# A change to a kernel

A Trainium2 kernel in raw Bass. Each change is traced through the code before it is run; then its result is given, and at the end why.

## The inputs

From the reference program:

~~~python
D_MODEL = 1024
BATCH = 1
SEQ = 256
DEPTH = 2
HEAD_DIM = 64
LRU_WIDTH = D_MODEL // 2
LRU_BLOCKS = LRU_WIDTH // HEAD_DIM
SB_HEADS = D_MODEL // 256
FOX_HEADS = D_MODEL // 256
SB_WIDTH = SB_HEADS * HEAD_DIM
FOX_WIDTH = FOX_HEADS * HEAD_DIM
D_MIX = LRU_WIDTH + SB_WIDTH + FOX_WIDTH
CONV_WIDTH = 4
LRU_C = 8.0
D_FF = 2816
Q_BLOCK = 128
N_SUB = 3
EPS = 1e-6
SPLIT_SIZES = (LRU_WIDTH, LRU_WIDTH,
               SB_WIDTH, SB_WIDTH, SB_WIDTH,
               FOX_WIDTH, FOX_WIDTH, FOX_WIDTH,
               FOX_HEADS)
N_IN = sum(SPLIT_SIZES)
SPLIT_POINTS = tuple(int(v) for v in np.cumsum(SPLIT_SIZES)[:-1])
CHUNK = 64
NEG_INF = -1e30
N_MIXERS = 4
GROUP_W = D_MODEL // N_MIXERS
D_MIX_2 = N_MIXERS * GROUP_W
POOL_WINDOWS = (2, 4, 8, 16)
N_POOL_GROUPS = len(POOL_WINDOWS)
POOL_GROUP = GROUP_W // N_POOL_GROUPS
CA_HEADS = GROUP_W // HEAD_DIM
CA_LEFT_CHUNKS = 8
CA_MAX_REL = 256
CA_REL_SIZE = CHUNK + CA_MAX_REL
SA_HEADS = GROUP_W // HEAD_DIM
def setup_inputs(seed=0):
    out = dict(first_inputs(seed))
    for name, value in second_inputs(seed + 1).items():
        if name != "x":
            out[name + "_2"] = value
    return out
def setup_inputs(seed=0):
    import zlib
    import numpy as np
    out = dict(_drawn_inputs(seed))
    spreads = {}
    factors = {'b_rgate': 8.0,
     'b_igate': 8.0,
     'g_mix_2': 3.311,
     'pool_scale_2': 4.66,
     'ca_rel_2': 2.877,
     'mla_g_cq_2': 8.0,
     'mla_g_ckv_2': 7.61,
     'g_group_2': 4.321,
     'g_ffn_2': 4.576}
    for name, (base, spread) in spreads.items():
        noise = np.random.default_rng([zlib.crc32(name.encode()), seed]).standard_normal(out[name].shape)
        drawn = base * np.exp(spread * noise) if base else spread * noise
        out[name] = jnp.asarray(drawn.astype(out[name].dtype))
    for name, factor in factors.items():
        out[name] = (out[name] * factor).astype(out[name].dtype)
    return out
~~~

## The kernel

This version passes the check below. Parts that the changes do not touch are left out, as marked.

~~~python
from contextlib import ExitStack
import numpy as np
import concourse.bass as bass
from concourse import mybir
F32 = mybir.dt.float32
F32R = mybir.dt.float32r
ALU = mybir.AluOpType
ACT = mybir.ActivationFunctionType
AX = mybir.AxisListType
D = 1024
S = 256
KD = 8
NF = 22
# ... lines 14 to 22 stand in the diff
LNEXP = "natural_log_exp_and_others"
def columns(spec):
    at, out = 0, {}
    for name, n in spec:
        out[name] = at
        at += n
    return out, at
# ... lines 30 to 41 left out
SUBS = [("ffn", 0, 0), ("mix1", 0, 1), ("ffn", 0, 2), ("ffn", 1, 0), ("mix1", 1, 1), ("ffn", 1, 2),
        ("mix2", 0, 0), ("ffn", 0, 1), ("mix2", 1, 0), ("ffn", 1, 1)]
NSUB = len(SUBS)
NTICK = {"ffn": 33, "mix1": 14, "mix2": 14}
FIRST_ADA = 8
ADA_N = (21, 3, 19, 19, 2, 18, 3, 20, 3, 4)
NADA = 120
FFN_AT = {n: j for j, n in enumerate(n for n in range(NSUB) if SUBS[n][0] == "ffn")}
ATT0 = {1: 0, 4: 2, 6: 4, 8: 10}
TR0 = {1: 0, 4: 3, 6: 6, 8: 15}
MIX_AT = {1: 0, 4: 1, 6: 2, 8: 3}
PROJ0 = {1: 0, 4: 10, 6: 20, 8: 30}
# ... lines 54 to 69 stand in the diff
        def sb(name, shape, dtype=F32):
            return ctx.enter_context(nc.sbuf_tensor(name, shape, dtype))
# ... lines 72 to 78 stand in the diff
        pad = sb("pad", [128, 16])
        WH = sb("WH", [128, NSPLIT, HALF], F32R)
        WL = sb("WL", [128, NSPLIT, HALF], F32R)
        WFH = sb("WFH", [128, 2, 32], F32R)
        WFL = sb("WFL", [128, 2, 32], F32R)
        SQ = sb("SQ", [128, KD, S])
        cn_at = nc.sbuf_base
        CN = sb("CN", [128, NCONST])
        identr, causalr, sbposr = (nc.alloc_sbuf_tensor_at(k + "r", [128, 128], F32R, offset=cn_at + 4 * CONST[k])
                                   for k in ("ident", "causal", "sbpos"))
        VC = sb("VC", [128, NVEC])
        MOD = sb("MOD", [128, 240])
        AB = sb("AB", [128, 96])
        SM_ = sb("SMALL", [128, 188])
        R = sb("R", [128, S])
        CB = sb("CB", [128, D])
        SCR_N = 22248
        scr_at = nc.sbuf_base
        SCR = sb("SCR", [128, SCR_N])
# ... lines 98 to 104 stand in the diff
        s_hi, s_lo, s_half = sem("s_hi"), sem("s_lo"), sem("s_half")
        s_cload, s_cb, s_mod, s_shift, s_modh = (sem("s_" + k) for k in ("cload", "cb", "mod", "shift", "modh"))
        s_astep, s_dstep = sem("s_astep"), sem("s_dstep")
        s_xr, s_xg, s_xgl, s_fss, s_frs, s_fa, s_fd = (sem("s_" + k) for k in ("xr", "xg", "xgl", "fss", "frs", "fa", "fd"))
        s_xt, s_x0, s_sq, s_ss, s_r = sem("s_xt"), sem("s_x0"), sem("s_sq"), sem("s_ss"), sem("s_r")
        s_xn, s_hh, s_hl = sem("s_xn"), sem("s_hh"), sem("s_hl")
        s_ab, s_yh, s_yl, s_psum, s_free, s_early = (sem("s_" + k) for k in ("ab", "yh", "yl", "psum", "free", "early"))
        s_pstep, s_lamr = sem("s_pstep"), sem("s_lamr")
        s_silu, s_glu, s_ah, s_al = sem("s_silu"), sem("s_glu"), sem("s_ah"), sem("s_al")
        s_op, s_x = sem("s_op"), sem("s_x")
        s_lam, s_lame, s_wfa, s_exact = sem("s_lam"), sem("s_lame"), sem("s_wfa"), sem("s_exact")
        s_prep, s_wfh, s_zero1, s_zero2 = sem("s_prep"), sem("s_wfh"), sem("s_zero1"), sem("s_zero2")
        s_proj = sem("s_proj")
        s_asc, s_amx, s_aex = sem("s_asc"), sem("s_amx"), sem("s_aex")
        s_atr, s_apt, s_apv = sem("s_atr"), sem("s_apt"), sem("s_apv")
        s_gnsq, s_gnss, s_gnr = sem("s_gnsq"), sem("s_gnss"), sem("s_gnr")
        s_gny, s_gnh, s_gnl = sem("s_gny"), sem("s_gnh"), sem("s_gnl")
        s_u, s_gate, s_gelusq, s_gelup, s_sig, s_lrut, s_lrue = (sem("s_" + k) for k in (
            "u", "gate", "gelusq", "gelup", "sig", "lrut", "lrue"))
        s_om, s_mult, s_ylru = sem("s_om"), sem("s_mult"), sem("s_ylru")
        s_wf, s_fabs, s_fln, s_F = sem("s_wf"), sem("s_fabs"), sem("s_fln"), sem("s_F")
        s_fxsq, s_fxss, s_fxr, s_fox = sem("s_fxsq"), sem("s_fxss"), sem("s_fxr"), sem("s_fox")
        s_z, s_zl, s_zs, s_cum, s_ze, s_spv, s_fsel = (sem("s_" + k) for k in ("z", "zl", "zs", "cum", "ze", "spv", "fsel"))
        s_tk, s_relu, s_wsum, s_sel = sem("s_tk"), sem("s_relu"), sem("s_wsum"), sem("s_sel")
        s_savt, s_sav, s_krp, s_gcq, s_msq, s_mss, s_mr, s_rq, s_mn, s_rope, s_qkr = (sem("s_" + k) for k in (
            "savt", "sav", "krp", "gcq", "msq", "mss", "mr", "rq", "mn", "rope", "qkr"))
        s_mq, s_mk, s_mv, s_mkv, s_mlamask, s_zcak = (sem("s_" + k) for k in ("mq", "mk", "mv", "mkv", "mlamask", "zcak"))
        s_pmix, s_poolmm = sem("s_pmix"), sem("s_poolmm")
        s_o, s_oss, s_od, s_ot, s_oh, s_ol = (sem("s_" + k) for k in ("o", "oss", "od", "ot", "oh", "ol"))
        s_op2, s_xp = sem("s_op2"), sem("s_xp")
# ... lines 135 to 149 left out
        units, UNIT0 = [], []
        for n, (kind, l, j) in enumerate(SUBS):
            UNIT0.append(len(units))
            if kind == "mix1":
                units += [(A[f"win{l}"][i], HALF) for i in range(8)] + [(A[f"winv{l}"][i], HALF) for i in range(2)]
                units += [(A[f"wout{l}"][i], HALF) for i in range(4)]
            elif kind == "mix2":
                units += [(A[f"win2_{l}"][i], HALF) for i in range(4)] + [(A[f"win2kv_{l}"], HALF // 2)]
                units += [(A[f"win2_{l}"][i], HALF) for i in (4, 5, 6)] + [(A[f"win2v_{l}"], HALF), (A[f"win2_{l}"][7], HALF)]
                units += [(A[f"wout2_{l}"][i], HALF) for i in range(4)]
            else:
# ... lines 161 to 182 stand in the diff
        class Scratch:
            at = 0
        def scr(n):
            a = Scratch.at
            Scratch.at += n
            assert Scratch.at <= SCR_N, Scratch.at
            return SCR[:, a:a + n]
        x_rows, xr_rows = (SCR[:, a:a + 2048].rearrange("p (t d) -> p t d", t=2) for a in (0, 2048))
        G6 = SCR[:, 2 * NF * S:2 * NF * S + 1536].rearrange("p (i s) -> p i s", i=6)
# ... lines 192 to 203 left out
        Scratch.at = max(Scratch.at, 2 * NF * S + 1536)
# ... lines 205 to 213 left out
        Scratch.at = SCR_N - 512
        JK = scr(256)
        DG = [scr(128) for _ in range(2)]
        Scratch.at = 0
# ... lines 218 to 242 left out
        Scratch.at = max(Scratch.at, 2 * NF * S + 1536)
# ... lines 244 to 247 left out
        TCA, TSA = [[v3(scr(1024), 4), v3(scr(512), 4)] for _ in range(2)]
        SW2 = scr(1792)
        PSR = scr(256)
        assert Scratch.at <= SCR_N - 512
        CAK = SQ[:, 0:4, :]
        OT = [SQ[:, 4 + i, :] for i in range(4)]
        XG = v3(SCR[:, 13000:15048], KD)
        OUT = SCR[:, 15200:17248].rearrange("p (t d) -> p t d", t=2)
# ... lines 256 to 261 stand in the diff
            n = 128 * (t + 1)
            return P2_SM[a % 2][:, 0:4 * n].rearrange("p (h k) -> p h k", h=4)
        def score_bank(n, b, t):
            w = 128 * (t + 1)
            return PS[:, b:b + t + 1, :].rearrange("p a s -> p (a s)").rearrange("p (h k) -> p h k", h=4)
        def depth_of(n):
            return NF if SUBS[n][0] == "ffn" else KD
        def down_half(n):
            return 2 * UNIT0[n + 1] - KD * depth_of(n) // 8
        def down_bank(n, c):
            return (4, 5, 0, 1, 2, 3, 4, 5)[c] if n + 1 < NSUB else (4, 5, 0, 1, 3, 4, 5, 3)[c]
# ... lines 273 to 284 left out
        def summed2(n, r, c):
            k, k0 = (len(ROUNDS[SUBS[n][0]][i]) for i in (r, 0))
            last = (k0 * KD if r else 0) + k * c + k - 1
            if last % 8 == 7:
                return s_half, down_half(n) + last // 8 + 1
            return s_op2, 8 * MIX_AT[n] + 4 * r + c // 2 + 1
        def out_banks(n, r):
            return ((0, 1, 4, 5) if SUBS[n][0] == "mix1" else (0, 1), (2, 3, 0, 1))[r]
        def out_bank2(n, r, c):
            banks = out_banks(n, r)
            return PS[:, banks[c % len(banks)], 0:256]
# ... lines 296 to 301 left out
        def gains_of(n):
            return f"gmix{SUBS[n][1]}" if SUBS[n][0] == "mix1" else f"ggroup{SUBS[n][1]}"
        block = ctx.enter_context(nc.Block())
        @block.sync
        def _(e):
            e.dma_start(VC[:, :], A["vecs"]).then_inc(s_vec, 16)
            e.dma_start(CN[:, FIRST:], A["consts"][:, FIRST:]).then_inc(s_const, 16)
            crow = A["crow"]
            def spread_c(v):
# ... lines 311 to 347 stand in the diff
                    e.wait_ge(done, g + 1)
                    e.dma_start(A["out"][128 * t:128 * t + 128, 512 * g:512 * g + 512],
                                OUT[:, t, 512 * g:512 * g + 512]).then_inc(s_out, 16)
            e.wait_ge(s_out, 64)
        @block.gpsimd
        def _(e):
# ... lines 354 to 362 left out
            for rows in (FQ[64:68, :, :], FK[96:100, :, :]):
                e.dma_start(rows.rearrange("p a s -> p (a s)"), A["onehead"]).then_inc(s_fsel, 16)
            def square_sums(m):
                for c in range(1, KD - 1):
# ... lines 367 to 369 left out
                    e.tensor_tensor(SQ[:, c, :], SQ[:, c - 1, :], SQ[:, c, :], ALU.add).then_inc(s_psum, 1)
            def softplus():
# ... lines 372 to 384 left out
                for m in (11, 9, 7, 5, 3, 1):
                    step(e.tensor_tensor(p_, p_, q_, ALU.mult))
                    step(ts(p_, p_, 1.0 / m, None, ALU.add))
                step(e.tensor_tensor(p_, p_, s_, ALU.mult))
                step(ts(p_, p_, 2.0, None, ALU.mult))
                step(e.tensor_tensor(p_, p_, z, ALU.add))
                for l in range(2):
                    ts(spl[:, 8 * l:8 * l + 4], p_[:, 4 * l:4 * l + 4], 8.0, None, ALU.mult)
                    ts(spl[:, 8 * l + 4:8 * l + 8], p_[:, 4 * l:4 * l + 4], -8.0, None, ALU.mult)
                    last = ts(SM_[:, 156 + l:157 + l], vec(f"gqk{l}"), 0.125, None, ALU.mult)
                last.then_inc(s_prep, 1)
# ... lines 396 to 405 stand in the diff
                    e.dma_start(SW2[:, 0:1536], A[f"mla{l}"]).then_inc(s_mlaw, 16)
                    e.dma_start(SW2[:, 1536:1792], A[f"poolw{l}"]).then_inc(s_poolw, 16)
                    row = A[f"pscale{l}"]
                    e.dma_start(PSR, bass.AP(tensor=row.tensor, offset=row.offset, ap=[[0, 128], [1, 256]])).then_inc(s_poolw, 16)
                    if l == 1:
                        e.wait_ge(s_asc, ATT0[6] + 6)
                    toeplitz(TCA, A[f"carel{l}"], s_toe_ca)
                    e.wait_ge(s_wsum, 2 * l + 2)
                    e.memset(CAK, 0.0).then_inc(s_zcak, 1)
                if n == 5:
# ... lines 416 to 420 left out
                    for i, buf in enumerate((QH, KH)):
                        e.dma_start(buf[96:99, :, :].rearrange("p a s -> p (a s)"), A["mlamask"][i]).then_inc(s_mlamask, 16)
# ... lines 423 to 426 left out
        def _(e):
            def mm(out, lhsT, rhs, start=True, stop=True, skip=False):
                return e.matmul(out, lhsT, rhs, start=start, stop=stop, skip_group_check=skip)
            def cols(i, n, out, first):
                wh, wl = (v3(w, KD) for w in half_of(i))
                e.wait_ge(s_hi, i + 1)
                if first:
                    if n > 0:
                        e.wait_ge(s_lo, i + 1)
# ... lines 436 to 440 left out
                    if n == 0:
                        e.wait_ge(s_lo, i + 1)
# ... lines 443 to 447 left out
                else:
# ... lines 449 to 451 left out
                    e.wait_ge(s_lo, i + 1)
# ... lines 453 to 462 left out
            def early(n, p, b):
                i = 2 * UNIT0[n] + p
                wh, wl = (v3(w, KD) for w in half_of(i))
                out = PS[:, b, 0:S + 2]
                if p == 0:
                    e.wait_ge(s_x, 8 * n - 3)
                e.wait_ge(s_hi, i + 1)
                if p == 3:
                    e.wait_ge(s_lo, i + 1)
                    for k in range(KD):
                        mm(out, wh[:, k, :], HH[:, k, 0:S + 2], start=k == 0, stop=False)
                        mm(out, wh[:, k, :], HL[:, k, 0:S + 2], start=False, stop=False)
                        mm(out, wl[:, k, :], HH[:, k, 0:S + 2], start=False, stop=k == KD - 1).then_inc(s_free if k < KD - 1 else s_half, 1)
# ... lines 476 to 482 left out
                e.wait_ge(s_lo, i + 1)
# ... lines 484 to 500 left out
            def tokens(n, u, b, freed, between):
                e.wait_ge(s_proj, PROJ0[n] + freed)
                for i in range(2):
                    h = 2 * UNIT0[n] + 2 * u + i
                    wh, wl = (v3(w, 4) for w in half_of(h))
                    e.wait_ge(s_hi, h + 1)
# ... lines 507 to 511 left out
                    e.wait_ge(s_lo, h + 1)
# ... lines 513 to 526 left out
            def out_round(n, r, between):
                ks, hr = ROUNDS[SUBS[n][0]][r], down_half(n) + r * len(ROUNDS[SUBS[n][0]][0])
                m8 = 8 * MIX_AT[n]
                for c in range(KD):
                    out = out_bank2(n, r, c)
                    if r == 0 and c >= len(out_banks(n, 0)):
                        e.wait_ge(s_xp, m8 + c + 1 - len(out_banks(n, 0)))
                    if r == 1 and c in (2, 3):
                        e.wait_ge(s_xp, m8 + c + 5)
                    if r == 1 and c >= 4:
                        e.wait_ge(s_x, 8 * n + c - 3)
                    for j, k in enumerate(ks):
                        i = len(ks) * c + j
                        h = hr + i // 8
                        wh, wl = (v3(w, KD) for w in half_of(h))
                        if i % 8 == 0:
                            e.wait_ge(s_hi, h + 1)
                        if c == 0 and SUBS[n][0] == "mix1" and k < 4:
                            e.wait_ge(s_gnl, 4 * SUBS[n][1] + k + 1)
# ... lines 546 to 549 left out
                        if i % 8 == 0:
                            e.wait_ge(s_lo, h + 1)
# ... lines 552 to 564 left out
            def token_sums(c):
                e.wait_ge(s_sq, 8 * NSUB - 8 + c + 1)
# ... lines 567 to 570 left out
            def out_proj(n, xh, xl, ready):
                kt = depth_of(n)
                h0 = down_half(n)
                for i in range(KD * kt):
                    c, k, g = i // kt, i % kt, i % 8
                    h = h0 + i // 8
                    wh, wl = (v3(w, KD) for w in half_of(h))
                    if g == 0:
                        e.wait_ge(s_hi, h + 1)
                    if k == 0 and chunk_ahead(n, c) >= 0:
                        e.wait_ge(s_x, 8 * n + chunk_ahead(n, c) + 1)
# ... lines 582 to 586 left out
                    if g == 0:
                        e.wait_ge(s_lo, h + 1)
# ... lines 589 to 602 left out
            def ffn(n):
                j = FFN_AT[n]
                for f in range(NF):
                    if f >= 5:
                        e.wait_ge(s_glu, NF * j + f - 4)
# ... lines 608 to 613 left out
                out_proj(n, lambda k: AH[:, k, :], lambda k: AL[:, k, :], lambda k: e.wait_ge(s_al, NF * j + k + 1))
# ... lines 615 to 740 left out
            def mixer2(n):
# ... lines 742 to 744 left out
                def latent(u, b, freed):
                    e.wait_ge(s_proj, p0 + freed)
                    out = PS[:, b, 0:256]
                    for i in range(2):
                        h = h0 + 2 * u + i
                        wh, wl = (v3(w, 4) for w in half_of(h))
                        e.wait_ge(s_hi, h + 1)
# ... lines 752 to 754 left out
                        e.wait_ge(s_lo, h + 1)
# ... lines 756 to 952 left out
        def _(e):
            count = {"step": 0, "half": 0}
# ... lines 955 to 959 left out
                e.preload_act_table_set(LNEXP)
            def hi_half(i):
                u = i // 2
# ... lines 963 to 972 stand in the diff
            def gained(m, c):
                e.wait_ge(s_x, 8 * m - 7 + c)
                if c == 0:
                    e.wait_ge(s_ab, m + 1)
                    shift = MOD[:, 24 * m:24 * m + 8].rearrange("p (k o) -> p k o", o=1).to_broadcast([128, KD, 2])
                    e.activation(HH[:, :, S:S + 2], shift, ACT.Copy)
                e.activation(HH[:, c, 0:S], X[:, c, :], ACT.Copy, scale=AB[:, 8 * m + c:8 * m + c + 1]).then_inc(s_yh, 1)
            def square(m, c):
                e.activation(SQ[:, c, :], X[:, c, :], ACT.Square).then_inc(s_sq, 1)
# ... lines 982 to 986 left out
            def normalised(m):
                for c in range(KD):
# ... lines 989 to 991 left out
                    else:
                        e.wait_ge(s_half, 2 * UNIT0[m] + 4)
                    e.activation(HH[:, c, 0:S], SQ[:, c, :], ACT.Identity, bias=MOD[:, 24 * m + c:24 * m + c + 1],
                                 scale=1.0).then_inc(s_hh, 1)
            def renewed(n, c):
                if c == KD - 1 and SUBS[n][0] == "ffn":
                    hi_half(2 * (UNIT0[n + 1] + 1))
                if n + 1 < NSUB:
# ... lines 1000 to 1007 stand in the diff
                for u in range(NTICK[SUBS[n][0]])[-depth_of(n) // 2:]:
                    if u > NF:
                        hi(UNIT0[n] + u + 1)
                    for c in ends_in(n, u - (NTICK[SUBS[n][0]] - depth_of(n) // 2)):
                        renewed(n, c)
            def ffn(n):
                j = FFN_AT[n]
                def rounded(f):
                    e.wait_ge(s_glu, NF * j + f + 1)
                    e.activation(AH[:, f, :], G6[:, 3 + f % 3, :], ACT.Copy).then_inc(s_ah, 1)
# ... lines 1018 to 1026 left out
                for f in range(2 if n > 0 else 0, NF):
# ... lines 1028 to 1035 left out
                    if n == 0 and f == 16:
                        e.wait_ge(s_const_rest, 16)
                        for exact, k in ((identr, "ident"), (causalr, "causal"), (sbposr, "sbpos")):
                            e.activation(exact[:, :], const(k), ACT.Copy).then_inc(s_exact, 1)
                    if f >= 3:
                        e.wait_ge(s_al, NF * j + f - 2)
                    e.wait_ge(s_half, 2 * (UNIT0[n] + f) + 2)
                    e.activation(G6[:, f % 3, :], PS[:, up_bank(f), 0:256], ACT.Silu).then_inc(s_silu, 1)
# ... lines 1044 to 1065 left out
            def tile_out(n, o):
                at, t = OTILES[SUBS[n][0]][o - OUT0[n]]
# ... lines 1068 to 1072 left out
            def mixer1(n):
# ... lines 1074 to 1076 left out
                def projected(u, out, b, scale=1.0):
                    e.wait_ge(s_half, h0 + 2 * u + 2)
                    e.activation(out, pair(b), ACT.Copy, scale=scale).then_inc(s_proj, 1)
# ... lines 1080 to 1102 left out
                def by_keys(r):
                    e.wait_ge(s_atr, r0 + r + 1)
                    e.activation(PT[:, r, :], PS[:, 6 + r % 2, :], ACT.Copy).then_inc(s_apt, 1)
# ... lines 1106 to 1171 left out
                for k in range(4):
                    e.wait_ge(s_gny, 4 * l + k + 1)
                    e.activation(YH[:, k, :], LG[:, k, :], ACT.Copy).then_inc(s_gnh, 1)
# ... lines 1175 to 1184 left out
                hi_half(2 * u0 + 24)
                tile_out(n, o0 + 2)
                hi_half(2 * u0 + 25)
                tile_out(n, o0 + 3)
# ... lines 1189 to 1196 stand in the diff
                a0, r0, p0, o0 = ATT0[n], TR0[n], PROJ0[n], OUT0[n]
                def landed_in(u):
                    e.wait_ge(s_half, h0 + 2 * u + 2)
                def projected(u, out, b, scale=1.0):
                    landed_in(u)
                    e.activation(out, pair(b), ACT.Copy, scale=scale).then_inc(s_proj, 1)
                def by_head(dst, b):
                    src = pair(b)
                    e.activation(dst[0:64, 0:4:2, :], src[0:64, :, :], ACT.Copy)
                    return e.activation(dst[0:64, 1:4:2, :], src[64:128, :, :], ACT.Copy)
# ... lines 1207 to 1213 left out
                def exponents2(a, t, scale, turns):
                    p3, s3, st = softmax2_of(a, t), score_bank(n, 2, t), stat[a % 2]
                    at = 4 if a < a0 + 2 else 0
# ... lines 1217 to 1222 left out
                def by_keys(r, kt, tiles):
                    e.wait_ge(s_atr, r + 1)
                    e.wait_ge(s_apv, tiles)
                    e.activation(PT2[:, kt, :], PS[:, 4 + r % 2, :], ACT.Copy).then_inc(s_apt, 1)
# ... lines 1227 to 1239 left out
                e.activation(SAK[64:128, 1, :], PS[0:64, 0, 0:256], ACT.Copy).then_inc(s_proj, 1)
# ... lines 1241 to 1250 left out
                e.activation(IW, v3(PS[:, 7, 0:256], 2)[:, :, 64:72], ACT.Copy, scale=float(8 ** -0.5 * 64 ** -0.5)).then_inc(s_sav, 1)
# ... lines 1252 to 1254 left out
                e.activation(CKV, PS[:, 0, 0:256], ACT.Copy).then_inc(s_proj, 1)
# ... lines 1256 to 1272 left out
                e.activation(MV, pair(7), ACT.Copy).then_inc(s_mkv, 1)
# ... lines 1274 to 1299 left out
                e.activation(CAK[64:128, 1:4:2, :], src[64:128, :, :], ACT.Copy).then_inc(s_proj, 1)
# ... lines 1301 to 1313 left out
                hi_half(2 * u0 + 24)
                tile_scale(n, o0 + 7)
                tile_out(n, o0 + 5)
                hi_half(2 * u0 + 25)
                tile_out(n, o0 + 6)
                tile_out(n, o0 + 7)
# ... lines 1320 to 1327 stand in the diff
            e.wait_ge(s_lam, 1)
            e.activation(SM_[:, 136:144], SM_[:, 128:136], ACT.Exp, scale=-1.0).then_inc(s_lame, 1)
            e.wait_ge(s_const, 16)
            e.wait_ge(s_xload, 16)
            for t in range(2):
                step(e.activation(xr_rows[:, t, :], x_rows[:, t, :], ACT.Square, accum_out=rs0[:, t:t + 1]))
            step(e.activation(rs0, rs0, ACT.Ln, bias=eps, scale=1.0 / D))
            step(e.activation(rs0, rs0, ACT.Exp, scale=-0.5))
            for t in range(2):
                e.activation(xr_rows[:, t, :], x_rows[:, t, :], ACT.Copy, scale=rs0[:, t:t + 1]).then_inc(s_xr, 1)
            for b in range(4):
                e.wait_ge(s_xt, b + 1)
                e.activation(X[:, 2 * b:2 * b + 2, :], pair(b), ACT.Copy).then_inc(s_x0, 1)
            for i in range(2):
                e.activation(WFH[:, i, :], vec(f"wf{i}", 0, 32), ACT.Copy).then_inc(s_wfa, 1)
            e.wait_ge(s_ab, 1)
            for c in range(KD):
# ... lines 1345 to 1347 left out
                else:
                    e.wait_ge(s_mod, 4 + c // 2 + 1)
# ... lines 1350 to 1369 left out
            e.activation(rs0, rs1, ACT.Copy).then_inc(s_frs, 1)
            for g in range(2):
                e.wait_ge(s_xt, 8 + g + 1)
                e.activation(OUT[:, 0, 512 * g:512 * g + 512], PS[:, (6, 0)[g], :], ACT.Copy, scale=rs1[:, 0:1]).then_inc(s_fa, 1)
        @block.vector
        def _(e):
# ... lines 1376 to 1382 left out
            def tt(out, a, b, op):
                return e.tensor_tensor(out, a, b, op)
            def stt(out, a, s, b, op0, op1):
                return e.scalar_tensor_tensor(out=out, in0=a, scalar=s, in1=b, op0=op0, op1=op1)
            def lo_half(i):
                u = i // 2
                if u >= len(units):
                    return
# ... lines 1391 to 1406 stand in the diff
                    ins.then_inc(s_mod, 1)
                elif i < 4:
                    ins.then_inc(s_shift, 1)
                elif i >= FIRST_ADA:
# ... lines 1411 to 1417 stand in the diff
            def gains(m):
                g = vec(f"gnorm{m // 3}", 8 * (m % 3), 8) if m < 6 else vec((f"g2mix{(m - 6) // 2}", f"gffn{(m - 6) // 2}")[m % 2], 0, 8)
                e.wait_ge(s_mod, 12 * m + 8 if m > 0 else 4)
                stt(AB[:, 8 * m:8 * m + 8], MOD[:, 24 * m + 8:24 * m + 16], 1.0, g, ALU.add, ALU.mult).then_inc(s_ab, 1)
            def norm(m):
                e.wait_ge(s_r, m)
                for c in range(KD):
                    gain = AB[:, 8 * m + c:8 * m + c + 1]
                    stt(SQ[:, c, :], X[:, c, :], gain, R[:, :], ALU.mult, ALU.mult).then_inc(s_xn, 1)
            def normalised(m):
                for k in range(KD):
                    e.wait_ge(s_hh, 8 * m + k + 1)
                    stt(HL[:, k, 0:S], SQ[:, k, :], MOD[:, 24 * m + k:24 * m + k + 1], HH[:, k, 0:S].bitcast(F32), ALU.add,
                        ALU.subtract).then_inc(s_hl, 1)
            def gained(m, c):
                e.wait_ge(s_yh, 8 * m - 7 + c)
                if c == 0:
                    shift = MOD[:, 24 * m:24 * m + 8].rearrange("p (k o) -> p k o", o=1).to_broadcast([128, KD, 2])
                    tt(HL[:, :, S:S + 2], shift, HH[:, :, S:S + 2].bitcast(F32), ALU.subtract)
                stt(HL[:, c, 0:S], X[:, c, :], AB[:, 8 * m + c:8 * m + c + 1], HH[:, c, 0:S].bitcast(F32), ALU.mult,
                    ALU.subtract).then_inc(s_yl, 1)
            def early(n, u, out):
                e.wait_ge(s_r, n)
                e.wait_ge(s_half, 2 * (UNIT0[n] + u) + 2)
                b = PS[:, 2 + 2 * u:4 + 2 * u, :]
                e.tensor_copy(SM_[:, 160 + 2 * u:162 + 2 * u].rearrange("p (a o) -> p a o", o=1), b[:, :, S:S + 1])
                tt(out, b[:, :, 0:S], R.rearrange("p (o s) -> p o s", o=1).to_broadcast([128, 2, S]), ALU.mult).then_inc(s_early, 1)
            def gates(n):
                gcol = MOD[:, 24 * n + 16:24 * n + 24]
                e.wait_ge(s_mod, 12 * n + 12)
# ... lines 1448 to 1453 left out
            def residual(n, c):
                e.wait_ge(*summed(n, c))
                stt(X[:, c, :], PS[:, down_bank(n, c), 0:256], MOD[:, 24 * n + 16 + c:24 * n + 17 + c], X[:, c, :], ALU.mult,
                    ALU.add).then_inc(s_x, 1)
            def down(n):
                kind = SUBS[n][0]
                gates(n)
                first = NTICK[kind] - depth_of(n) // 2
                for t in range(first, NTICK[kind]):
                    if t > NF:
                        lo(UNIT0[n] + t + 1)
                    for c in ends_in(n, t - first):
                        residual(n, c)
                        if n == NSUB - 1 and c == KD - 1:
                            e.wait_ge(s_x, 8 * NSUB)
                            ts(XG[:, c, :], X[:, c, :], vec("gfinal", c), None, ALU.mult, None).then_inc(s_xgl, 1)
                        if n + 1 < NSUB:
                            gained(n + 1, c)
                    ada(n, t)
            def ffn(n):
# ... lines 1474 to 1487 stand in the diff
                    lo_half(2 * UNIT0[n] + 4)
                    normalised(n)
                    lo_half(2 * UNIT0[n] + 5)
                    early(n, 0, G6[:, 0:2, :])
                    early(n, 1, G6[:, 4:6, :])
                for f in range(2 if n > 0 else 0, NF):
# ... lines 1494 to 1508 stand in the diff
                e.wait_ge(s_oss, o + 1)
                if o >= OUT0[n] + 2:
                    e.wait_ge(s_ot, o - 1)
                ts(DG[o % 2], ident1, SM_[:, 114 + o % 2:115 + o % 2], None, ALU.mult, None).then_inc(s_od, 1)
            def tile_rest(n, o):
                at, t = OTILES[SUBS[n][0]][o - OUT0[n]]
                q = slice(128 * t, 128 * t + 128)
                e.wait_ge(s_oh, o + 1)
                for c in range(2):
                    last = stt(YL[:, at + c, q], PS[:, turn_bank(n, o), 256 + 128 * c:384 + 128 * c], vec(gains_of(n), at + c),
                               YH[:, at + c, q].bitcast(F32), ALU.mult, ALU.subtract)
                last.then_inc(s_ol, 1)
            def partial(n, c):
# ... lines 1522 to 1527 stand in the diff
                a0, r0, p0, o0 = ATT0[n], TR0[n], PROJ0[n], OUT0[n]
                cw, cbv = VEC[f"convw{l}"], VEC[f"convb{l}"]
                F0, F1 = FT[0:4, 0, :], FT[0:4, 1, :]
                def conv(i):
                    e.wait_ge(s_proj, p0 + i // 2 + 1)
                    step(ts(U[:, i, :], LX[:, i, 3:259], VC[:, cw + 12 + i:cw + 13 + i], VC[:, cbv + i:cbv + i + 1],
                            ALU.mult, ALU.add))
                    for j in (2, 1):
                        step(stt(U[:, i, :], LX[:, i, j:j + 256], VC[:, cw + 4 * j + i:cw + 4 * j + i + 1], U[:, i, :],
                                 ALU.mult, ALU.add))
                    stt(U[:, i, :], LX[:, i, 0:256], VC[:, cw + i:cw + i + 1], U[:, i, :], ALU.mult, ALU.add).then_inc(s_u, 1)
# ... lines 1539 to 1546 left out
                def maxima(t):
                    e.wait_ge(s_asc, a0 + t + 1)
                    e.tensor_reduce(stat[t][:, 0:4], score_bank(n, (2, 4)[t], t), AX.X, ALU.max, negate=True).then_inc(s_amx, 1)
# ... lines 1550 to 1584 left out
                tt(GT, GT, LG, ALU.mult).then_inc(s_gelup, 1)
# ... lines 1586 to 1590 left out
                stt(F1, F0, -1.0, F0, ALU.mult, ALU.max).then_inc(s_fabs, 1)
# ... lines 1592 to 1597 left out
                stt(TT, q, 1.0, TT, ALU.add, ALU.mult).then_inc(s_om, 1)
# ... lines 1599 to 1611 left out
                tt(LG, U, GT, ALU.mult).then_inc(s_ylru, 1)
# ... lines 1613 to 1622 left out
                for k in range(4):
                    stt(LG[:, k, :], LG[:, k, :], vec(f"gmix{l}", k), GT[:, 0, :], ALU.mult, ALU.mult).then_inc(s_gny, 1)
# ... lines 1625 to 1627 left out
                for k in range(4):
                    e.wait_ge(s_gnh, 4 * l + k + 1)
                    tt(YL[:, k, :], LG[:, k, :], YH[:, k, :].bitcast(F32), ALU.subtract).then_inc(s_gnl, 1)
# ... lines 1631 to 1645 left out
                partial(n, 3)
                diagonal(n, o0 + 2)
                diagonal(n, o0 + 3)
                lo_half(2 * u0 + 24)
                partial(n, 4)
                tile_rest(n, o0 + 2)
                partial(n, 5)
                tile_rest(n, o0 + 3)
                lo_half(2 * u0 + 25)
# ... lines 1655 to 1672 stand in the diff
                a0, r0, p0, o0 = ATT0[n], TR0[n], PROJ0[n], OUT0[n]
                rq = SM_[:, 118:120]
                def index_sum(t):
                    m = 128 * (t + 1)
# ... lines 1677 to 1679 left out
                    for h in range(8):
                        e.wait_ge(s_relu, 6 * l + (h // 4 + 1 if t == 0 else 3 + h // 2))
                        ins = stt(sc, rl[:, h, :], IW[:, t, h:h + 1], chunk_of[t] if h == 0 else sc, ALU.mult, ALU.add)
# ... lines 1683 to 1694 left out
                def selected(t):
# ... lines 1696 to 1698 left out
                    ts(WKR[t][:, :], wk, BIG, -BIG, ALU.mult, ALU.add).then_inc(s_sel, 1)
                def key_turn():
# ... lines 1701 to 1706 left out
                    tt(KH[64:96, :, :], k1.rearrange("p (o s) -> p o s", o=1).to_broadcast([32, 4, 256]),
                       k2.rearrange("p (o s) -> p o s", o=1).to_broadcast([32, 4, 256]), ALU.add).then_inc(s_qkr, 1)
# ... lines 1709 to 1718 left out
                def latent_norm():
                    e.wait_ge(s_mr, l + 1)
                    stt(CKV, CKV, vec(f"gckv{l}"), MSQ[:, 3, :], ALU.mult, ALU.mult).then_inc(s_mn, 1)
# ... lines 1722 to 1741 left out
                def pooled(t, o):
                    e.wait_ge(s_poolmm, 2 * l + t + 1)
                    tile_free(o)
                    tt(OT[o % 4], PS[:, 6, 0:256], PSR, ALU.mult).then_inc(s_o, 1)
                def pool_sums(part):
# ... lines 1747 to 1757 left out
                    else:
# ... lines 1759 to 1762 left out
                        tt(U2, U2, PU[:, :, 16:272], ALU.subtract).then_inc(s_pmix, 1)
# ... lines 1764 to 1818 left out
                partial(n, 0)
                share(n, 1)
                lo_half(2 * u0 + 23)
                attended2(a0 + 3, o0 + 5)
                partial(n, 1)
                diagonal(n, o0 + 5)
                maxima2(a0 + 5, 1)
                attended2(a0 + 4, o0 + 6)
                partial(n, 2)
                share(n, 2)
# ... lines 1829 to 1861 stand in the diff
            ada_half(4, 0)
            ada_half(4, 1)
            e.wait_ge(s_lame, 1)
            step(ts(SM_[:, 164:172], SM_[:, 136:144], 2.0, None, ALU.add, None))
            ts(SM_[:, 128:136], vec("lam", 0, 8), -1.0, 0.0, ALU.mult, ALU.max)
            e.reciprocal(SM_[:, 164:172], SM_[:, 164:172]).then_inc(s_lamr, 1)
            for i in range(5, 8):
                ada_half(i, 0)
                ada_half(i, 1)
            gains(0)
            def first_remainder(k):
                e.wait_ge(s_hh, k + 1)
                tt(HL[:, k, 0:S], SQ[:, k, :], HH[:, k, 0:S].bitcast(F32), ALU.subtract).then_inc(s_hl, 1)
# ... lines 1875 to 1932 left out
def lay_out(a):
    def panels(w, n, half=128):
# ... lines 1935 to 1950 left out
    for l in range(2):
# ... lines 1952 to 1991 left out
        part, at = {}, 0
# ... lines 1993 to 2027 left out
def program(nc, arrays):
    A = {}
    for name, x in arrays.items():
        A[name] = nc.dram_tensor("in_" + name, x.shape, F32, kind="ExternalInput").ap()
    A["out"] = nc.dram_tensor("out", (256, 1024), F32, kind="ExternalOutput").ap()
# ... lines 2033 to 2041 left out
~~~

## The check

Each version is built for the chip and then run in the instruction-level simulator with its race detector on. The run must end, and the outputs must be finite and agree with the reference within bounds. A version can fail by a data race, a semaphore race, a deadlock, NaN or inf, wrong values, a read of memory that it has not written, or a refusal by the build. The simulator fills memory that was never written with NaN and refuses most reads of bytes that still belong to an earlier tile. The race detector takes semaphore waits and drains, with what follows from them, as order. Queue order serves between TensorE's matmuls and transposes, except in the row-tile case below; on another engine it does not order a compute instruction's write after an earlier compute instruction's read, whatever the distance. It also counts as data races, when nothing orders them, two engines on one PSUM bank and 32-partition quadrant, reads included; two matmuls from different row tiles of one tiling mode into one bank and quadrant; and two Pool instructions in which different Q7 cores both read or both write the same 16 partitions, the cores being counted from each operand's start partition. A wait on an engine's compute instruction covers its earlier compute instructions. Most reads of SBUF or PSUM bytes last written under another tensor's name are refused, padding included.

## Change 1, to the kernel above

~~~diff
--- before.py
+++ after.py
@@ -14,9 +14,8 @@
 EPS = 1e-6
 BIG = 2.0 ** 100
 LOWEST = -3.0e38
-SLOT = 2048
 HALF = 1024
-NSLOT = 4
+NSLOT = 8
 NSPLIT = 4
 TOPK = 64
 GELU_C = 0.7978845608028654
@@ -54,16 +53,13 @@
 ROUNDS = {"mix1": ((0, 1, 2, 3), (6, 7, 4, 5)), "mix2": ((6, 7, 0, 1), (4, 5, 2, 3))}
 OTILES = {"mix1": ((6, 0), (6, 1), (4, 0), (4, 1)), "mix2": ((6, 0), (0, 0), (6, 1), (0, 1), (4, 0), (4, 1), (2, 0), (2, 1))}
 OUT0 = {1: 0, 4: 4, 6: 8, 8: 16}
-ADA_AT = {"mix1": (7, 7, 8, 8, 9, 10), "mix2": (9, 9, 10, 10, 10, 11)}
+SHARE_AT = {"mix1": (17, 17, 19, 19, 21, 23), "mix2": (21, 22, 23, 23, 25, 25)}
+def half_panel(n, q):
+    return FIRST_ADA + sum(ADA_N[:n]) + q // 2, q % 2
 def ada_halves(n, t):
-    first = FIRST_ADA + sum(ADA_N[:n])
     halves = range(2 * ADA_N[n])
-    if SUBS[n][0] == "ffn":
-        ticks = NF - 3 if n == NSUB - 1 else NTICK["ffn"] - 3
-        at = [q for q in halves if 3 + q * ticks // len(halves) == t]
-    else:
-        at = [q for q in halves if ADA_AT[SUBS[n][0]][q] == t]
-    return [(first + q // 2, q % 2) for q in at]
+    ticks = NF - 3 if n == NSUB - 1 else NTICK["ffn"] - 3
+    return [half_panel(n, q) for q in halves if 3 + q * ticks // len(halves) == t]
 def build(nc, A):
     ctx = ExitStack()
     with ctx:
@@ -72,7 +68,7 @@
         def sem(name):
             return ctx.enter_context(nc.semaphore(name))
         PS = ctx.enter_context(nc.psum_tensor("PS", [128, 8, 512], F32))
-        ring = sb("ring", [128, NSLOT, SLOT])
+        ring = sb("ring", [128, NSLOT, HALF])
         X = sb("X", [128, KD, S])
         HH = sb("HH", [128, KD, 320], F32R)
         HL = sb("HL", [128, KD, 320], F32R)
@@ -98,7 +94,6 @@
         AH = nc.alloc_sbuf_tensor_at("AH", [128, NF, S], F32R, offset=scr_at)
         AL = nc.alloc_sbuf_tensor_at("AL", [128, NF, S], F32R, offset=scr_at + 4 * NF * S)
         s_slot = [sem(f"s_slot{i}") for i in range(NSLOT)]
-        s_ada = [sem(f"s_ada{j}") for j in range(2)]
         s_const, s_const_rest, s_vec, s_xload = sem("s_const"), sem("s_const_rest"), sem("s_vec"), sem("s_xload")
         s_gates, s_mlaw, s_poolw = sem("s_gates"), sem("s_mlaw"), sem("s_poolw")
         s_toe_sa, s_toe_ca, s_out = sem("s_toe_sa"), sem("s_toe_ca"), sem("s_out")
@@ -161,22 +156,25 @@
                 up, down = (f"up{l}{j // 2}", f"down{l}{j // 2}") if n < 6 else (f"ffn13_{l}", f"ffn2_{l}")
                 units += [(A[up][i], HALF) for i in range(NF)] + [(A[down][i], HALF) for i in range(11)]
         UNIT0.append(len(units))
-        used_up = [("unit", 0, 0)]
-        for n in range(NSUB):
-            for t in range(NTICK[SUBS[n][0]]):
-                if UNIT0[n] + t + 1 < len(units):
-                    used_up.append(("unit", UNIT0[n] + t + 1, 0))
-                used_up += [("ada", i, j) for i, j in ada_halves(n, t)]
+        loads = [("ada", (i + 4) % 8, j) for i in range(FIRST_ADA) for j in range(2)] + [("half", 0, 0), ("half", 1, 0)]
+        for n, (kind, _, _) in enumerate(SUBS):
+            for t in range(NTICK[kind]):
+                for j in range(2):
+                    h = 2 * (UNIT0[n] + t + 1) + j
+                    if h < 2 * len(units):
+                        loads.append(("half", h, 0))
+                    if kind != "ffn":
+                        loads += [("ada", *half_panel(n, q)) for q in range(2 * ADA_N[n]) if SHARE_AT[kind][q] == h - 2 * UNIT0[n]]
+                if kind == "ffn":
+                    loads += [("ada", i, j) for i, j in ada_halves(n, t)]
+        place = {load: p for p, load in enumerate(loads)}
         def ada_source(i):
             return (f"ada{i // 36}", i % 36) if i < 72 else (f"mod{(i - 72) // 24}", (i - 72) % 24)
-        def unit_landed(i):
-            return s_slot[i % 3], 16 * (2 + i // 3 + 1)
-        def unit_at(i):
-            return ring[:, i % 3, :]
-        def ada_landed(i, j):
-            return (s_slot[i % 4], 16 * ((i + 4) % 8 // 4 + 1)) if i < FIRST_ADA else (s_ada[j], 16 * (i - FIRST_ADA + 1))
-        def ada_at(i, j):
-            return ring[:, i % 4 if i < FIRST_ADA else 3, D * j:D * j + D]
+        def landed(load):
+            p = place[load]
+            return s_slot[p % NSLOT], 16 * (p // NSLOT + 1)
+        def slot_of(load):
+            return ring[:, place[load] % NSLOT, :]
         def half_of(i):
             n = units[i // 2][1]
             return WH[:, i % NSPLIT, 0:n], WL[:, i % NSPLIT, 0:n]
@@ -256,6 +254,8 @@
         stat = [SM_[:, 32 + 16 * i:48 + 16 * i] for i in range(4)]
         spl = SM_[:, 96:112]
         rs0, rs1 = SM_[:, 0:2], SM_[:, 2:4]
+        def first_rank(i):
+            return (i + 4) % 8 if i < FIRST_ADA else i
         def softmax_of(t):
             return v3(P_SM[t], 4)
         def softmax2_of(a, t):
@@ -311,37 +311,29 @@
                 row = bass.AP(tensor=crow.tensor, offset=crow.offset + D * v, ap=[[0, 128], [1, D]])
                 e.dma_start(CB[:, :], row).then_inc(s_cload, 16)
             spread_c(0)
-            def load_unit(i):
-                source, n = units[i]
-                e.dma_start(unit_at(i)[:, 0:2 * n], source).then_inc(s_slot[i % 3], 16)
-            def load_half(i, j):
-                name, k = ada_source(i)
-                e.dma_start(ada_at(i, j), A[name][k][:, D * j:D * j + D]).then_inc(s_ada[j], 16)
-            for p in range(FIRST_ADA):
-                i = (p + 4) % 8
-                if p >= 4:
-                    e.wait_ge(s_mod, p - 3)
-                name, k = ada_source(i)
-                e.dma_start(ring[:, p % 4, :], A[name][k]).then_inc(s_slot[p % 4], 16)
-                if p == 2:
+            for p, (kind, i, j) in enumerate(loads):
+                if p >= NSLOT:
+                    was, o, side = loads[p - NSLOT]
+                    if was == "half":
+                        e.wait_ge(s_lo, o + 1)
+                    elif o < FIRST_ADA:
+                        e.wait_ge(s_mod, first_rank(o) + 1)
+                    elif side == 0:
+                        e.wait_ge(s_modh, o - FIRST_ADA + 1)
+                    else:
+                        e.wait_ge(s_mod, o + 1)
+                    if (o, side) == (71, 1):
+                        spread_c(1)
+                if kind == "ada":
+                    name, k = ada_source(i)
+                    e.dma_start(ring[:, p % NSLOT, :], A[name][k][:, D * j:D * j + D]).then_inc(s_slot[p % NSLOT], 16)
+                else:
+                    source, w = units[i // 2]
+                    at = w * (i % 2)
+                    e.dma_start(ring[:, p % NSLOT, 0:w], source[:, at:at + w]).then_inc(s_slot[p % NSLOT], 16)
+                if p == 5:
                     e.dma_start(x_rows, A["x"].rearrange("(t p) d -> p t d", p=128)).then_inc(s_xload, 16)
-            for i in range(3):
-                e.wait_ge(s_mod, 4 + i + 1)
-                load_unit(i)
-            e.wait_ge(s_mod, 8)
-            load_half(FIRST_ADA, 0)
-            load_half(FIRST_ADA, 1)
-            for v, (kind, i, j) in enumerate(used_up):
-                if kind == "unit":
-                    if i + 3 < len(units):
-                        e.wait_ge(s_lo, 2 * i + 2)
-                        load_unit(i + 3)
-                elif i + 1 < NADA:
-                    e.wait_ge(*((s_modh, i - FIRST_ADA + 1) if j == 0 else (s_mod, i + 1)))
-                    if (i, j) == (71, 1):
-                        spread_c(1)
-                    load_half(i + 1, j)
-                if v == 3:
+                if p == 28:
                     e.dma_start(CN[:, 0:FIRST], A["consts"][:, 0:FIRST]).then_inc(s_const_rest, 16)
             for g in range(2):
                 for t, done in enumerate((s_fa, s_fd)):
@@ -396,10 +388,17 @@
                 for l in range(2):
                     e.wait_ge(s_wfa, l + 1)
                     e.tensor_tensor(WFL[:, l, :], vec(f"wf{l}", 0, 32), WFH[:, l, :].bitcast(F32), ALU.subtract).then_inc(s_wfh, 1)
+            def remainders(n):
+                j = FFN_AT[n]
+                for f in range(NF):
+                    e.wait_ge(s_ah, NF * j + f + 1)
+                    e.tensor_tensor(AL[:, f, :], G6[:, 3 + f % 3, :], AH[:, f, :].bitcast(F32), ALU.subtract).then_inc(s_al, 1)
             softplus()
             for n, (kind, l, _) in enumerate(SUBS):
                 if n > 0:
                     e.wait_ge(s_xn, 8 * n + 1)
+                if kind == "ffn":
+                    remainders(n)
                 if kind == "mix1":
                     e.dma_start(SW1[:, :], A[f"gates{l}"]).then_inc(s_gates, 16)
                 if kind == "mix2":
@@ -963,10 +962,10 @@
                 if u >= len(units):
                     return
                 w = units[u][1]
-                e.wait_ge(*unit_landed(u))
+                e.wait_ge(*landed(("half", i, 0)))
                 if i >= NSPLIT:
                     e.wait_ge(s_half, i - NSPLIT + 1)
-                e.activation(half_of(i)[0], unit_at(u)[:, w * (i % 2):w * (i % 2) + w], ACT.Copy).then_inc(s_hi, 1)
+                e.activation(half_of(i)[0], slot_of(("half", i, 0))[:, 0:w], ACT.Copy).then_inc(s_hi, 1)
             def hi(u):
                 hi_half(2 * u)
                 hi_half(2 * u + 1)
@@ -1000,8 +999,6 @@
                     gained(n + 1, c)
                 e.wait_ge(s_x, 8 * n + c + 1)
                 square(n + 1, c)
-                if c == KD - 1 and SUBS[n][0] != "ffn":
-                    hi_half(2 * (UNIT0[n + 1] + 1))
                 if n + 1 == NSUB and c < KD - 1:
                     e.activation(XG[:, c, :], X[:, c, :], ACT.Copy, scale=vec("gfinal", c)).then_inc(s_xg, 1)
             def down(n):
@@ -1189,8 +1186,10 @@
                 hi(u0 + 13)
                 for c in range(KD):
                     renewed(n, c)
-                    if c in (2, 4):
-                        hi_half(2 * u0 + 28 + (c - 2) // 2)
+                    if c == 2:
+                        hi_half(2 * u0 + 28)
+                for h in (29, 30):
+                    hi_half(2 * u0 + h)
             def mixer2(n):
                 l = SUBS[n][1]
                 u0, h0 = UNIT0[n], 2 * UNIT0[n]
@@ -1320,8 +1319,10 @@
                 hi(u0 + 13)
                 for c in range(KD):
                     renewed(n, c)
-                    if c in (2, 4):
-                        hi_half(2 * u0 + 28 + (c - 2) // 2)
+                    if c == 2:
+                        hi_half(2 * u0 + 28)
+                for h in (29, 30):
+                    hi_half(2 * u0 + h)
             e.wait_ge(s_cload, 16)
             e.activation(CB[:, :], CB[:, :], ACT.Silu).then_inc(s_cb, 1)
             lnexp()
@@ -1391,16 +1392,16 @@
                 w = units[u][1]
                 wh, wl = half_of(i)
                 e.wait_ge(s_hi, i + 1)
-                tt(wl, unit_at(u)[:, w * (i % 2):w * (i % 2) + w], wh.bitcast(F32), ALU.subtract).then_inc(s_lo, 1)
+                tt(wl, slot_of(("half", i, 0))[:, 0:w], wh.bitcast(F32), ALU.subtract).then_inc(s_lo, 1)
             def lo(u):
                 lo_half(2 * u)
                 lo_half(2 * u + 1)
             def ada_half(i, j):
                 if (i, j) == (72, 0):
                     e.wait_ge(s_cb, 2)
-                e.wait_ge(*ada_landed(i, j))
+                e.wait_ge(*landed(("ada", i, j)))
                 bias = vec(f"bada{i // 36}", 2 * (i % 36) + j) if i < 72 else vec(f"bmod{(i - 72) // 24}", 2 * ((i - 72) % 24) + j)
-                w = ada_at(i, j)
+                w = slot_of(("ada", i, j))
                 ins = e.tensor_tensor_reduce(out=w, in0=w, in1=CB[:, :], scale=1.0, scalar=bias, op0=ALU.mult, op1=ALU.add,
                                              accum_out=MOD[:, 2 * i + j:2 * i + j + 1])
                 if j == 1:
@@ -1411,7 +1412,7 @@
                     ins.then_inc(s_modh, 1)
             def share(n, q):
                 if q < 2 * ADA_N[n]:
-                    ada_half(FIRST_ADA + sum(ADA_N[:n]) + q // 2, q % 2)
+                    ada_half(*half_panel(n, q))
             def ada(n, t):
                 for i, j in ada_halves(n, t):
                     ada_half(i, j)
@@ -1474,14 +1475,13 @@
                 j = FFN_AT[n]
                 def product(f):
                     e.wait_ge(s_silu, NF * j + f + 1)
+                    if f >= 3:
+                        e.wait_ge(s_al, NF * j + f - 2)
                     if n > 0 and f < 2:
                         ins = stt(G6[:, 3 + f, :], G6[:, 4 * f + 1, :], SM_[:, 161 + 2 * f:162 + 2 * f], G6[:, 4 * f, :], ALU.add, ALU.mult)
                     else:
                         ins = tt(G6[:, 3 + f % 3, :], PS[:, up_bank(f), 256:512], G6[:, f % 3, :], ALU.mult)
                     ins.then_inc(s_glu, 1)
-                def remainder(f):
-                    e.wait_ge(s_ah, NF * j + f + 1)
-                    tt(AL[:, f, :], G6[:, 3 + f % 3, :], AH[:, f, :].bitcast(F32), ALU.subtract).then_inc(s_al, 1)
                 if n > 0:
                     lo(UNIT0[n] + 1)
                     norm(n)
@@ -1494,15 +1494,11 @@
                     lo(UNIT0[n] + f + 1)
                     if n > 0 and f == 2:
                         product(0)
-                        remainder(0)
                     if f > 0:
                         product(f - 1)
                     ada(n, f)
-                    if f > 0:
-                        remainder(f - 1)
                 product(NF - 1)
                 lo_half(2 * (UNIT0[n] + NF + 1))
-                remainder(NF - 1)
                 lo_half(2 * (UNIT0[n] + NF + 1) + 1)
                 down(n)
             def diagonal(n, o):
@@ -1522,6 +1518,23 @@
                 e.wait_ge(*summed2(n, 0, c))
                 stt(X[:, c, :], out_bank2(n, 0, c), MOD[:, 24 * n + 16 + c:24 * n + 17 + c], X[:, c, :], ALU.mult,
                     ALU.add).then_inc(s_xp, 1)
+            def renewal(n):
+                u0 = UNIT0[n]
+                lo_half(2 * u0 + 26)
+                e.wait_ge(s_xp, 8 * MIX_AT[n] + 8)
+                for c in range(KD):
+                    e.wait_ge(*summed2(n, 1, c))
+                    stt(X[:, c, :], out_bank2(n, 1, c), MOD[:, 24 * n + 16 + c:24 * n + 17 + c], X[:, c, :], ALU.mult,
+                        ALU.add).then_inc(s_x, 1)
+                    if c == 2:
+                        lo_half(2 * u0 + 27)
+                    elif c > 0:
+                        gained(n + 1, 0 if c == 1 else c - 2 if c == 3 else c - 1)
+                    if c == 3:
+                        gained(n + 1, 2)
+                        lo_half(2 * u0 + 28)
+                gained(n + 1, KD - 1)
+                lo_half(2 * u0 + 29)
             def mixer1(n):
                 l = SUBS[n][1]
                 u0 = UNIT0[n]
@@ -1655,18 +1668,7 @@
                 partial(n, 6)
                 partial(n, 7)
                 gains(n + 1)
-                lo(u0 + 13)
-                e.wait_ge(s_xp, 8 * MIX_AT[n] + 8)
-                for c in range(KD):
-                    e.wait_ge(*summed2(n, 1, c))
-                    stt(X[:, c, :], out_bank2(n, 1, c), MOD[:, 24 * n + 16 + c:24 * n + 17 + c], X[:, c, :], ALU.mult,
-                        ALU.add).then_inc(s_x, 1)
-                    if c == 3:
-                        lo_half(2 * u0 + 28)
-                    if c > 0:
-                        gained(n + 1, c - 1)
-                gained(n + 1, KD - 1)
-                lo_half(2 * u0 + 29)
+                renewal(n)
             def mixer2(n):
                 l = SUBS[n][1]
                 u0 = UNIT0[n]
@@ -1829,33 +1831,22 @@
                 tile_rest(n, o0 + 4)
                 diagonal(n, o0 + 6)
                 partial(n, 3)
+                share(n, 3)
                 attended2(a0 + 5, o0 + 7)
                 lo_half(2 * u0 + 24)
                 partial(n, 4)
                 tile_rest(n, o0 + 5)
                 diagonal(n, o0 + 7)
-                share(n, 3)
                 partial(n, 5)
+                lo_half(2 * u0 + 25)
                 tile_rest(n, o0 + 6)
+                partial(n, 6)
                 share(n, 4)
-                lo_half(2 * u0 + 25)
-                partial(n, 6)
                 tile_rest(n, o0 + 7)
-                share(n, 5)
                 partial(n, 7)
                 gains(n + 1)
-                lo(u0 + 13)
-                e.wait_ge(s_xp, 8 * MIX_AT[n] + 8)
-                for c in range(KD):
-                    e.wait_ge(*summed2(n, 1, c))
-                    stt(X[:, c, :], out_bank2(n, 1, c), MOD[:, 24 * n + 16 + c:24 * n + 17 + c], X[:, c, :], ALU.mult,
-                        ALU.add).then_inc(s_x, 1)
-                    if c == 3:
-                        lo_half(2 * u0 + 28)
-                    if c > 0:
-                        gained(n + 1, c - 1)
-                gained(n + 1, KD - 1)
-                lo_half(2 * u0 + 29)
+                share(n, 5)
+                renewal(n)
             e.wait_ge(s_vec, 16)
             stt(SM_[:, 128:136], vec("lam", 0, 8), -1.0, vec("lam", 0, 8), ALU.mult, ALU.max).then_inc(s_lam, 1)
             e.wait_ge(s_cb, 1)
~~~

### Trace

1. Hunks in order.
- Constants: `SLOT` goes, `NSLOT` 4 to 8.
- `ADA_AT` becomes `SHARE_AT`; `half_panel` is new; `ada_halves` keeps only the ffn formula.
- `ring` becomes [128, 8, 1024]; `s_ada` goes; `s_slot` has 8 semaphores.
- `loads`, `place`, `landed`, `slot_of` replace the unit and ada addressing; `first_rank` is new.
- Sync: one loop over `loads`, waiting on `s_lo`, `s_mod`, `s_modh`.
- Pool: `remainders(n)` writes `AL` from `G6`, `AH`; waits `s_ah`, increments `s_al`.
- ScalarE: `hi_half` reads one slot per half; mixer tails issue halves 28, 29, 30.
- VectorE: `lo_half`, `ada_half`, `share` use slots; `product` waits `s_al`; `remainder` goes; `renewal` is new; mixer2 moves `share` 3, 4, 5.

2. Space and semaphores. The ring stays 8192 floats per partition. Semaphores rise by 4 and fall by 2. Load p waits for `16 * (p // 8 + 1)` on `s_slot[p % 8]`, and load p+8 issues only after the consumer of load p, so each slot semaphore has one DMA in flight.

3. Startup. p=0..15 are panels 4,5,6,7,0,1,2,3, two halves each; p=16, 17 are halves 0, 1. p=8 has `loads[0]`=(ada,4,0), waits `s_mod>=1`, incremented by (4,1), which follows (4,0) on VectorE. p=15 waits `first_rank(7)+1`=4. p=16 (was ada 0) waits 5, p=23 waits 8. VectorE runs (4,·), 5..7, then `gains(0)` at `s_mod>=4`, matching. For o>=8, side 1: eight increments plus o-7 gives o+1, as written; side 0: `s_modh` counts o-7.

4. Does `(o, side) == (71, 1)` also fire for a weight half? Halves carry side 0, so only (ada,71,1) matches. It is tested at place+8, after `s_mod>=72`, so `CB` is overwritten after its last read. `ada_half(72,0)` waits `s_cb>=2`; sync must reach place(71,1)+8 without it. That p waits only on (71,1), and earlier p wait on loads before (71,1). No cycle on the sync side. Panels: 8+21+3+19+19+2=72, so 71 ends n=4 and 72 opens n=5. ScalarE's second `s_cb` increment is left out. Mix1 with ADA_N=2 has q=0..3 at halves 17,17,19,19, so `spread_c(1)` still issues inside n=4, around half 26.

5. The ring is now one FIFO of depth 8: a consumer of load p needs every load up to p-8 consumed. In an ffn, `loads` lists tick t as halves 2(t+1), 2(t+1)+1, then `ada_halves(n,t)`. VectorE runs `lo(UNIT0+f+1)` then `ada(n,f)`: the same order. At most two ada halves per tick (42 halves over 30 ticks; n=9: 8 over 19), none before t=3. ScalarE leads `lo` by at most `NSPLIT`=4 halves through `s_half`; four halves span two ticks with at most 4 ada loads, a lead of at most 8 places with the release already done by the `lo` of an earlier half. In `down`, `lo(t+1)` then `ada(n,t)` keeps the order.

6. Mixers. Is every q placed? h-2·UNIT0 runs 2..29, which holds 17..25; all q find a place. mix2 order: 21, q0, 22, q1, 23, q2, q3, 24, 25, q4, q5, 26, 27, 28, 29, next 30. VectorE order: q1, lo23, q2, q3, lo24, lo25, q4, q5, lo26: identical. mix1 order: 17,q0,q1,18,19,q2,q3,20,21,q4,22,23,q5,24. The mix1 `share` calls are left out; the printed part shows lo24, lo25 after them. Half 25 needs place-8, which is q3 (19,q2,q3,20,21,q4,22,23,q5,24,25: eight back from 25 is q3). The depth leaves slack of several halves either way.

7. Does any `gains` wait on a panel not yet reduced? `gains(n+1)` needs `s_mod>=12(n+1)+8`. n=6: needs 92; panels before n=6 end at 8+82=90, so `s_mod`=90; q1 gives 91, q3 gives 92. `share(n,3)` precedes `gains`; moving `share(n,5)` after it is harmless. n=8: needs 116; first panel 113, `s_mod`=113, q5 gives 116. `gains(9)` now comes before `share(8,5)`.

8. Following that count. Prefix sums of ADA_N: 21, 24, 43, 62, 64, 82, 85, 105, 108, 112; 8+112=120=`NADA`, so the sums agree with the constant. For n=8, `sum(ADA_N[:8])`=21+3+19+19+2+18+3+20=105, first panel 113, panels 113, 114, 115. `s_mod` is incremented only under `if j == 1:` in `ada_half`, once per panel; after panel i>=8 completes it reads i+1. Panel 113 (q0, q1) gives 114, panel 114 (q2, q3) gives 115, panel 115 (q4, q5) gives 116. `gains(9)` executes `e.wait_ge(s_mod, 12 * m + 8 ...)` with m=9: 116. It reads `MOD[:, 224:232]`, whose column 231 = 2·115+1 is the `accum_out` of (115,1), that is `share(8,5)`. The data and the count agree.

9. Order on VectorE after the change, end of mixer2: `share(n, 4)`, `tile_rest(n, o0 + 7)`, `partial(n, 7)`, `gains(n + 1)`, `share(n, 5)`, `renewal(n)`. Before the change `share(n, 5)` stood ahead of `gains`. The Trainium skill, "PSUM — Partial Sum Buffer", states that the VectorE queue is strict FIFO. At n=8 the wait for 116 stands while `s_mod`=115, and the only printed increment of `s_mod` lies behind it on the same queue. The step 7 remark "harmless" holds for n=6 only (92 reached at q3); at n=8 VectorE stops for ever.

10. Does something fail earlier? Pool `remainders`: operands `AL`, `G6`, `AH` are SBUF, float32r output as in the existing `WFL` line. All operands start at partition 0, so each core keeps its own 16 partitions. `product(f)` overwrites `G6[3+f%3]` after `s_al>=NF·j+f-2`, the remainder of f-3; `rounded` read it earlier, covered through `s_ah`. For n>0: `product(1)` reads `G6[4]`, `G6[5]`, writes 4; `product(2)` writes `G6[5]` with no `s_al` wait. Previously `remainder(1)` did not stand between in a way that covered this alone: old order was product(1), remainder(1) waiting `s_ah>=2`, which follows `s_glu>=2`, then product(2). That wait is gone. `product(2)` waits `s_silu>=NF·j+3`; whether ScalarE issues `rounded(1)` before Silu f=2 lies in lines left out. `lo_half` waits on `s_hi` between them may carry it too. A write after read on `G6[5]` is possible at n=2, undecided from the printed lines. `product(0)` and `product(1)` are now adjacent but touch 0,1,3 against 4,5.

11. `renewal`: c=1 gained 0; c=2 lo27; c=3 gained 1, 2, lo28; c=4..7 gained 3..6; then 7. All eight once, in order. `lo_half(27)` needs `hi(u0+13)`, issued before `renewed`. `summed2(n,1,3)` waits `s_half` for half 26 only; c>=4 use half 27, supplied at c=2. ScalarE `hi_half(28)` needs `s_half>=25`, half 24, done; `hi_half(30)` needs half 26. No cycle.

12. Weighing. The wait in `gains(9)` for `s_mod>=116` ahead of `share(8,5)` is certain on every schedule. The `G6[5]` write after read in step 10 would come earlier, at n=2, but is only possible and rests on unprinted ScalarE lines. The forecast is a hang in the second mixer2.

Verdict before the run: it deadlocks (chance of passing: 3 in 100).

### Result

The version deadlocked.

~~~text
DeadlockException: Deadlock detected!
simulate(): machine quiescent with 10 timeline(s) still parked — deadlock:
  Core 0: DVE waits for an instruction of its own.
  Core 0: DVE is stuck at I-23386 (TensorScalarPtr, kernel.py:1387): s_mod (Sem123) is 115 and must be >= 116. DVE I-23954 (ISA, kernel.py:1405) would add 1, but comes 2 instructions after this wait, on the same engine; 4 more instructions would add to it.
  Core 0: PE is stuck at I-14877 (EventSemaphore, just before kernel.py:428): s_x (Sem156) is 64 and must be >= 65. DVE I-23393 (TensorScalarPtr, kernel.py:1387) would add 1, but comes 5 instructions after I-23386, where DVE is stuck; 15 more instructions would add to it.
  Core 0: PL is stuck at I-2022 (TensorTensor, kernel.py:362): s_sq (Sem137) is 64 and must be >= 66. ACT I-19884 (Activation, kernel.py:980) would add 1, but comes 3 instructions after I-19880, where ACT is stuck; 15 more instructions would add to it.
  Core 0: ACT is stuck at I-19880 (EventSemaphore, just before kernel.py:977): s_x (Sem156) is 64 and must be >= 65. DVE I-23393 (TensorScalarPtr, kernel.py:1387) would add 1, but comes 5 instructions after I-23386, where DVE is stuck; 15 more instructions would add to i
~~~

## Trying a fix

Step 9 found this: DVE stands at `s_mod` 115 of 116 in `gains(9)`, and I-23954, in `share(8, 5)`, adds the missing 1 behind it. PE, PL and ACT follow; ACT's line is cut. The repair must put `share(n, 5)` before `gains(n + 1)`.

~~~diff
--- before.py
+++ after.py
@@ -1845,6 +1845,6 @@
                 tile_rest(n, o0 + 7)
                 partial(n, 7)
+                share(n, 5)
                 gains(n + 1)
-                share(n, 5)
                 renewal(n)
             e.wait_ge(s_vec, 16)
~~~

Panel 115 now brings `s_mod` to 116 before `gains(9)` waits for it. The ring order is unchanged: q4, q5, then half 26. In mix1 the call of `gains(5)` needs 68, which the run has passed. The last ffn was not reached and could still hide a fault; as for the `G6[5]` write after read of step 10, `lo` waits on `s_hi` between the two, which likely orders them. Passing is the likelier outcome. Chance of passing: 88 in 100.

The patched version passed the check.

The run confirms that the first deadlock is gone and that the last ffn completes; the patched version was not run on a chip. The patch cures the fault with no added wait, restoring two calls' order and keeping the ring, the Pool `remainders` and `renewal`. Mix1 uses `gains(n + 1)` too, and passed unaltered. The forecast's "`lo` waits on `s_hi` between the two, which likely orders them" guesses at left-out ScalarE lines; no race was reported there.

## Why change 1 failed

`ada_half` adds to `s_mod` only under `if j == 1:`, so for i>=8 the count reaches i+1 when the second half of panel i is reduced. `gains(m)` waits for `12 * m + 8`, and for m=9 that is exactly what the second half of panel 115 supplies. Before the change, `share(n, 5)` stood ahead of `gains(n + 1)`. The wait guards `MOD` column 231, so it cannot be lowered. A chip would hang too (not run): its VectorE queue is also strict FIFO.

The trace in hindsight. The forecast of a hang was right. Steps 8 and 9 decided it.

Step 7's "harmless" holds for n=6 alone, as step 9 corrected.

Step 11 is false in the halves it gives for round 1. `down_half(n)` is `2 * u0 + 20`, so `summed2(n, 1, 3)` waits for `s_half` to reach `2 * u0 + 26`, which is the end of half 25, not half 26. Chunks 4 and 5 use half 26, and only chunks 6 and 7 use half 27. Its conclusion of no cycle stands. Step 4's "around half 26" is half 27, eight places after (71, 1). Step 10 is false where it says that the old `remainder(1)` did not cover `G6[5]` alone: it waited for the `s_ah` increment of `rounded(1)`, which had waited for the `s_glu` increment of `product(1)`, and so it ordered `product(2)` after that read.

Step 4's second `s_cb` increment, step 6's mix1 `share` order and step 10's `G6[5]` doubt rested on left-out lines. The `G6[5]` doubt is settled for the check: the patched version keeps those lines and passed with the race detector on.

To carry over. When a call that increments a counting semaphore is moved below a wait on the same engine, recompute the awaited value for every instance of the shared routine; here n=6 had slack and n=8 needed exactly the moved increment.
